# A change to a kernel

A Trainium2 kernel in raw Bass. Each change is traced through the code before it is run; then its result is given, and at the end why.

## The inputs

From the reference program:

~~~python
D_MODEL = 2048
BATCH = 1
SEQ = 512
DEPTH = 1
P_DIM = 256
CONV_CH = 1024
CONV_WIDTH = 31
ATTN_HEADS = 8
ATTN_HEAD_DIM = 64
ATTN_V_DIM = 2 * ATTN_HEAD_DIM
Q_BLOCK = 128
N_BRANCHES = 2
PEER_HEADS = 8
PEER_N_KEYS = 128
PEER_N_EXPERTS = PEER_N_KEYS * PEER_N_KEYS
PEER_KEY_DIM = 256
PEER_HALF = PEER_KEY_DIM // 2
PEER_TOPK = 16
TOKEN_BLOCK = 128
LN_EPS = 1e-5
ALPHA = (2.0 * DEPTH) ** 0.25
BETA = (8.0 * DEPTH) ** -0.25
COL_CONV = 2 * CONV_CH
COL_Q = ATTN_HEADS * 2 * ATTN_HEAD_DIM
COL_K = ATTN_HEADS * 2 * ATTN_HEAD_DIM
COL_V = ATTN_HEADS * ATTN_V_DIM
COL_GATE = N_BRANCHES * D_MODEL
IN_COLS = COL_CONV + COL_Q + COL_K + COL_V + COL_GATE
SPLITS = (COL_CONV, COL_CONV + COL_Q, COL_CONV + COL_Q + COL_K, COL_CONV + COL_Q + COL_K + COL_V)
kernel_name = "hybrid_conv_diffattn_peer_deepnorm"
~~~

The reference program's inputs, by name, type and shape:

~~~text
x: float32 [1, 512, 2048]
p: float32 [1, 1, 512, 256]
w_in: float32 [1, 2048, 9216]
b_gate: float32 [1, 4096]
conv_dw_w: float32 [1, 31, 1, 1024]
conv_dw_b: float32 [1, 1024]
conv_ln_g: float32 [1, 1024]
conv_ln_b: float32 [1, 1024]
conv_w_out: float32 [1, 1024, 2048]
attn_lambda_q1: float32 [1, 64]
attn_lambda_k1: float32 [1, 64]
attn_lambda_q2: float32 [1, 64]
attn_lambda_k2: float32 [1, 64]
attn_subln_g: float32 [1, 128]
attn_w_o: float32 [1, 1024, 2048]
w_out: float32 [1, 2048, 2048]
ln1_g: float32 [1, 2048]
ln1_b: float32 [1, 2048]
peer_w_q: float32 [1, 2048, 2048]
peer_sub_keys: float32 [1, 8, 2, 128, 128]
peer_u: float32 [1, 16384, 2048]
peer_v: float32 [1, 16384, 2048]
ln2_g: float32 [1, 2048]
ln2_b: float32 [1, 2048]
ple_w_proj: float32 [1, 256, 2048]
ple_w_gate: float32 [1, 2048, 2048]
ple_b_gate: float32 [1, 2048]
~~~

## The kernel

This version passes the check below. Parts that the changes do not touch are left out, as marked.

~~~python
from contextlib import ExitStack
import concourse.bass as bass
from concourse import mybir
P = 128
F32 = mybir.dt.float32
F32R = mybir.dt.float32r
U32 = mybir.dt.uint32
ALU = mybir.AluOpType
ACT = mybir.ActivationFunctionType
AX = mybir.AxisListType
D = 2048
T = 512
TT = T // P
KD = D // P
CH = 1024
NH = 8
W = 31
NK = 128
TOPK = 16
PH = 8
ALPHA = 2.0 ** 0.25
LAM0 = 0.2
EPS = 1e-5
# ... lines 24 to 41 left out
NB = B8 + 2 * U8
NU = NB // 2
AHEAD = 4
FIRST_GATE_TAIL = 3 * NH
TD = T - P
NX = 32
TU = TD - NX
NJ = P // NX
NP = PH * TOPK
NRT = 6
PRE = 8
SOFT = 3
POST = PRE + 8 * NRT
RING = 4
NXP = NP // NJ
NUP = NXP + NP
N_TOP, N_REST = 4, 4
NCAND = N_TOP * TOPK + (TOPK - N_TOP) * N_REST
V_ROWS = [(0, 0, 0, 1, 2, 2, 2, 2), (1, 1, 1, 2, 1, 2, 1, 2), (1, 2, 1, 2, 1, 2, 1, 2), (1, 2, 1, 2, 1, 2, 1, 2),
          (1, 1, 1, 2, 1, 1, 1, 2), (1, 2, 1, 2, 1, 2, 1, 2), (1, 1, 1, 1, 0, 0, 0, 0)]
V_EARLY, V_LOOPED, V_EVE, V_LAST = 4, 4, 5, 6
V_PER = sum(V_ROWS[V_LOOPED])
V_START = [sum(sum(r) for r in V_ROWS[:n]) for n in range(V_EARLY + 1)]
V_START += [V_START[V_LOOPED] + 10 * V_PER]
V_START += [V_START[V_EVE] + sum(V_ROWS[V_EVE])]
assert V_START[V_LAST] + sum(V_ROWS[V_LAST]) == NUP
assert V_START[V_LOOPED] % 4 == 0 and 2 * V_PER % 4 == 0 and V_START[V_EARLY - 1] >= NXP
NTG = 24
TILE_DOTS = [j % 4 != 3 for j in range(32)]
POST_DOTS = [j % 5 != 4 and j < 20 for j in range(4 * (64 - POST))]
assert sum(TILE_DOTS) == NTG and NTG * NRT + sum(POST_DOTS) == NUP and NTG % RING == 0
assert NTG < NXP <= 2 * NTG
PUTS = 3 * NP
PUT_ROW = [6 + 150 * j // PUTS for j in range(PUTS)]
SUM_BLOCKS = 200
PUT_HEADS = [(a, h) for h in range(7) for a in (0, 1)]
PUT_HEADS += [(2, 0), (0, 7), (2, 1), (1, 7)] + [(2, h) for h in range(2, 8)]
PUT_ORDER = [(a, h * TOPK + k) for a, h in PUT_HEADS for k in range(TOPK)]
assert sorted(PUT_ORDER) == [(a, n) for a in range(TD // P) for n in range(NP)]
LEAD = 2
DVE_LO = B5 + 4 * PRE
C_BIAS, C_LNG, C_LNB, C_SLOPE, NCPAR = W, W + 1, W + 2, W + 3, W + 5
V_LN1G, V_LN1B, V_LN2G, V_LN2B, V_PLEB, V_BG, V_SUB = 0, 16, 32, 48, 64, 80, 112
NPV = 113
def build(nc, ws, xT, pT, cpar, pvec, lamT, keysT, u_tab, v_tab, out):
    out2 = out.rearrange("b t d -> (b t) d")
    gate_sp = nc.dram_tensor("gate_spill", (2 * KD, P, T), F32).ap()
    eg_sp = nc.dram_tensor("expert_spill", (NK, P, 2, TU), F32).ap()
    eg_flat = eg_sp.rearrange("k p c (t o) -> (k p c t) o", o=1)
    with ExitStack() as ctx:
        def sem(name):
            return ctx.enter_context(nc.semaphore(name))
        KB = 1024
        base = 16512
        size = 212832 - 64
        ctx.enter_context(nc.sbuf_tensor("arena", [P, size // 4], F32))
        def at(name, offset, shape, dt=F32):
            n = 4
            for s in shape[1:]:
                n *= s
            assert offset + n <= size, (name, offset + n, size)
            return nc.alloc_sbuf_tensor_at(name, shape, dt, offset=base + offset)
        o_raw, o_whi, o_wlo, o_ahi, o_alo, o_r, o_s, o_c = [
            k * KB for k in (0, 16, 32, 48, 80, 112, 144, 176)]
# ... lines 106 to 127 left out
        def small(name, shape, dt=F32):
            n = 4
            for s in shape[1:]:
                n *= s
            t = at(name, c[0], shape, dt)
            c[0] += (n + 31) // 32 * 32
            return t
        ident = small("ident", [P, P])
        ones = small("ones", [P, P])
        iota = small("iota", [P, NK])
        par = small("par", [P, NH, NCPAR])
        pv = small("pv", [P, NPV])
        lamv = small("lamv", [64, 4])
        lamp = small("lamp", [64, 2])
        lame = small("lame", [P, 2])
        nlam = small("nlam", [P, 1])
        sub8 = small("sub8", [P, 1])
        eps = small("eps", [P, 1])
        gcol = small("gcol", [P, TD // P])
        sel = small("sel", [P, NX])
        o_phase = c[0]
        glu = small("glu", [P, W - 1 + T])
        sg = small("sg", [P, T])
        sc = small("sc", [P, 2, T])
        aN = small("aN", [P, T])
        cur = small("cur", [P, NCPAR])
        nmx = small("nmx", [P, 2])
        sums = small("sums", [P, 2])
        rcp = small("rcp", [P, 2])
        rl = small("rl", [P, 1])
        ssq = small("ssq", [P, TT])
        rms = small("rms", [P, TT])
        rrms = small("rrms", [P, TT])
        assert c[0] <= o_phase + 12 * KB
        acc = sc[:, 0]
        o_after_ln = o_phase + 12 * KB
        c[0] = o_after_ln
        gout = small("gout", [P, 2, T])
        on = small("on", [P, T])
        oTf = small("oTf", [P, T])
        junk = small("junk", [P, P])
        zero = small("zero", [P, TU])
        assert c[0] <= size
        c[0] = o_s
# ... lines 172 to 208 left out
        grcp = small("grcp", [P, TT * PH])
        assert c[0] <= o_s + 16 * KB
        c[0] = o_s + 16 * KB
        know = small("know", [P, 2, TT, PH, TOPK])
        bpos = small("bpos", [P, TT, PH, TOPK], U32)
        pick = small("pick", [P, 2, TT, PH, TOPK])
        gn = small("gn", [P, TT, PH, TOPK])
        pab = small("pab", [P, 4, 2 * NP], U32)
        assert c[0] <= o_c
        c[0] = o_after_ln
        pabf = small("pabf", [P, 4, 2 * NP])
        pij = small("pij", [P, 2, 2 * NP])
        term = small("term", [P, 2, 2 * NP])
        assert c[0] <= o_after_ln + 8 * KB
        c[0] = o_phase
        gd = small("gd", [P, NP])
        idf = small("idf", [P, NP])
        idx = small("idx", [P, NP], U32)
        hd = small("hd", [P, NP])
        xg = small("xg", [P, 2, NXP])
        hx = small("hx", [P, NXP])
        goff = small("goff", [P, TD // P, NP], U32)
        gval = small("gval", [P, TD // P, NP])
        o_route = c[0]
        gflat = small("gflat", [P, TD // P, NP])
        gone = small("gone", [P, TD // P, NP])
        same = small("same", [P, 3, NP])
        xsrc = small("xsrc", [P, 2, NP])
        c[0] = o_route
        hg = small("hg", [P, 2, 2, 2, TU])
        wt = small("wt", [P, 2, TU])
        o_route_end = c[0]
        c[0] = max(c[0], o_after_ln + 8 * KB)
        hst = small("hst", [P, 2, TU])
        msum2 = at("msum2", o_after_ln, [P, T])
        sqo = [sqe, at("sqo1", o_xr, [P, 2, T]), at("sqo2", o_after_ln + 4 * KB, [P, 2, T])]
        sqsum = [at("sqsum0", o_mt, [P, T]), at("sqsum1", o_mt, [P, T]), at("sqsum2", o_after_ln + 2 * KB, [P, T])]
        o_p = c[0]
        c[0] = o_p
        assert c[0] <= size
        c[0] = o_after_ln
        sig = small("sig", [P, 2, T])
        yT = small("yT", [P, 2, T])
        phi = at("phi", c[0], [P, 2, T], F32R)
        yn = small("yn", [P, 2, TT, P])
        assert c[0] >= o_p
        pin = at("pin", c[0], [P, 2, T])
        plo = small("plo", [P, 2, T], F32R)
        assert c[0] <= size
        ps = [ctx.enter_context(nc.psum_tensor(f"bank{i}", [P, T], F32)) for i in range(4)]
        quad = ctx.enter_context(nc.psum_tensor("quad", [P, D], F32))
# ... lines 260 to 293 left out
        evac2 = sem("evac2")
        gl_in = [sem("gl_in0"), sem("gl_in1")]
        mix_ok = sem("mix_ok")
        xr_in = [sem("xr_in0"), sem("xr_in1")]
        res_ok = sem("res_ok")
        keys_in = sem("keys_in")
        evac4 = sem("evac4")
        sc_full = sem("sc_full")
        sc_free = sem("sc_free")
        zero_out = sem("zero_out")
        soft_in = sem("soft_in")
        soft_exp = sem("soft_exp")
        offs_ok = sem("offs_ok")
        sum_ok = sem("sum_ok")
        put = [sem(f"put{a}") for a in range(TD // P)]
        evac5 = sem("evac5")
        gelu_out = [sem("gelu_out0"), sem("gelu_out1")]
        hg_first = [sem(f"hg_first{i}") for i in range(2)]
        hg_in = [sem(f"hg_in{i}") for i in range(2)]
        x1t_full = sem("x1t_full")
        x1e_full = sem("x1e_full")
        x1e_ok = sem("x1e_ok")
        x1t_ok = sem("x1t_ok")
        xsrc_ok = sem("xsrc_ok")
        xg_in = sem("xg_in")
        hx_ok = sem("hx_ok")
        hx_gelu = sem("hx_gelu")
        rows_used = sem("rows_used")
        rows_in = [sem(f"rows_in{i}") for i in range(RING)]
        dots_ok = sem("dots_ok")
        hd_gelu = sem("hd_gelu")
# ... lines 325 to 343 left out
        block = ctx.enter_context(nc.Block())
        @block.sync
        def _(sp):
            def load_unit(u, s):
                nxt = sp.snap(u + 2)
                for half in range(2):
                    sp.wait_ge(lo_done, 2 * u + (half + 1))
                    sp.dma_start(raw[:, s, half], ws[nxt, :, half]).then_inc(raw_in[2 * s + half], 16)
# ... lines 352 to 361 left out
            with sp.Fori(0, NK // 4) as i:
# ... lines 363 to 365 left out
                sp.dma_start(eg_sp[bass.ds(k4, 4), :, 1].rearrange("k p t -> p k t"),
                             zero[:].unsqueeze(1).broadcast_to((P, 4, TU))).then_inc(zero_out, 16)
            with sp.Fori(NK // 4, (U1 + U1T) // 2) as i:
                for s in range(2):
                    load_unit(2 * i + s, s)
            def load_gates(j, s):
                j = sp.snap(j)
                sp.dma_start(gl[:, s, 0], gate_sp[j]).then_inc(gl_in[s], 16)
                sp.dma_start(gl[:, s, 1], gate_sp[j + KD]).then_inc(gl_in[s], 16)
# ... lines 375 to 387 left out
            def load_x(j, s):
                j = sp.snap(j)
                sp.dma_start(xr[:, s], xT[:, j]).then_inc(xr_in[s], 16)
# ... lines 391 to 402 left out
            def expert_loads(first, n):
                with sp.Fori(0, n) as i:
                    for s in range(2):
                        load_unit(2 * i + first + (B4 // 2 + s), s)
            def load_hg(k, s):
                k2 = sp.snap(k * 2)
                sp.dma_start(hg[:, s], eg_sp[bass.ds(k2, 2)].rearrange("k p c t -> p k c t")
                             ).then_inc(hg_in[s], 16)
# ... lines 411 to 415 left out
            def group_loads(g, first=False, hg_pairs=4):
                for k in range(8):
                    if first and k == 1:
                        for s in range(2):
                            sp.wait_ge(gelu_out[s], 16 * U5 // 2)
                    load_unit(g * 8 + (B6 // 2 + k), k % 2)
                    if k % 2 == 1 and k // 2 < hg_pairs:
                        sp.wait_ge(wt_ok, g * 8 + (8 + k + 1))
                        load_hg(sp.snap(g * 4 + (6 + k // 2)), k // 2 % 2)
            group_loads(0, first=True)
            with sp.Fori(1, 14) as g:
                group_loads(g)
            group_loads(14, hg_pairs=2)
            for k in range(8):
                load_unit(B6 // 2 + 15 * 8 + k, k % 2)
            with sp.Fori(0, (U7 + U8) // 2 - 1) as i:
                for s in range(2):
                    load_unit(2 * i + (B7 // 2 + s), s)
            for s in range(2):
                sp.wait_ge(out_done[s], 16 * KD // 2)
        @block.gpsimd
        def _(pool):
            nc.gpsimd.memset(ones[:], 1.0)
            nc.gpsimd.memset(eps[:], EPS)
            nc.gpsimd.memset(zero[:], 0.0)
            nc.gpsimd.iota(gcol[:], [[P, TD // P]], base=TU, channel_multiplier=1,
                           allow_small_or_imprecise_dtypes=True)
            nc.gpsimd.memset(ident[:], 0.0)
            nc.gpsimd.memset(glu[:, 0:W - 1], 0.0)
            nc.gpsimd.iota(iota[:], [[1, NK]], base=0, channel_multiplier=0,
                           allow_small_or_imprecise_dtypes=True)
            nc.gpsimd.iota(nd[:], [[1, T]], base=-(T - P), channel_multiplier=-1,
                           allow_small_or_imprecise_dtypes=True)
            pool.drain()
            nc.gpsimd.affine_select(out=ident[:], in_=ident[:], compare_op=ALU.not_equal, fill=1.0,
                                    base=0, pattern=[[-1, P]], channel_multiplier=1)
            nc.gpsimd.affine_select(out=nd[:], in_=nd[:], compare_op=ALU.is_ge, fill=-1e30,
                                    base=T - P, pattern=[[-1, T]], channel_multiplier=1)
            pool.drain().then_inc(const_ok, 1)
            def lo_part(b, s):
                pool.wait_ge(hi_done, b + 1)
                nc.gpsimd.tensor_tensor(wlo[:, s], raw[:, s // 2, s % 2], whi[:, s].bitcast(F32),
                                        ALU.subtract).then_inc(lo_done, 1)
            def lo_parts(first, n):
                with pool.Fori(0, n // 4) as i:
                    for s in range(4):
                        lo_part(4 * i + (first + s), s)
            def sum_squares(i, n):
                for k in range(1, n, 2):
                    pool.wait_ge(ln[i]["sqr"], k + 1)
                    this = sqo[i][:, k // 2 % 2]
                    if k == 1:
                        ad = nc.gpsimd.tensor_copy(sqsum[i][:], this)
                    else:
                        pool.drain()
                        ad = nc.gpsimd.tensor_tensor(sqsum[i][:], sqsum[i][:], this, ALU.add)
                    ad.then_inc(ln[i]["sqr_sum"], 1)
            def spread_picks():
                pool.wait_ge(xsrc_ok, 1)
                for j in range(NJ):
                    pool.dma_start(xg[j * NX:(j + 1) * NX], xsrc[P - NX:P, :, j * NXP:(j + 1) * NXP]
                                   ).then_inc(xg_in, 16)
            def put_gate(a, n):
                if n == 0:
                    pool.wait_ge(zero_out, 16 * NK // 4)
                if n % TOPK == 0 and n:
                    pool.wait_ge(put[a], 16 * n)
                here = slice(0, min(P, TU - a * P))
                nc.gpsimd.indirect_dma_start(
                    eg_flat, bass.IndirectOffsetOnAxis(ap=goff[here, a, n:n + 1], axis=0),
                    gval[here, a, n:n + 1], None).then_inc(put[a], 16)
            def put_gates(n):
                these = [j for j in range(PUTS) if PUT_ROW[j] == n]
                if these:
                    pool.wait_ge(sum_ok, these[-1] + 1)
                for j in these:
                    put_gate(*PUT_ORDER[j])
            def gather_u():
                for n in range(NUP):
                    if n >= RING:
                        pool.wait_ge(rows_used, n - RING + 1)
                    if n == RING // 2:
                        pool.wait_ge(offs_ok, 1)
                    at_col = xg[:, 0, n:n + 1].bitcast(U32) if n < NXP else idx[:, n - NXP:n - NXP + 1]
                    nc.gpsimd.indirect_dma_start(
                        urows[:, n % RING], None, u_tab,
                        bass.IndirectOffsetOnAxis(ap=at_col, axis=0)).then_inc(rows_in[n % RING], 16)
                    put_gates(n)
            def first_gates():
                for a in range(TD // P):
                    pool.wait_ge(put[a], 16 * NP)
                for s in range(2):
                    pool.wait_ge(gelu_out[s], 16 * 6)
                for n in range(6):
                    if n >= 2:
                        pool.wait_ge(wt_ok, 2 * n - 2)
                    pool.dma_start(hg[:, n % 2], eg_sp[2 * n:2 * n + 2].rearrange("k p c t -> p k c t")
                                   ).then_inc(hg_first[n % 2], 16)
            def gather_v():
                pool.wait_ge(blk_done, B6)
                for n in range(NUP):
                    if n >= RING:
                        pool.wait_ge(rows_used, NUP + n - RING + 1)
                    at_col = xg[:, 0, n:n + 1].bitcast(U32) if n < NXP else idx[:, n - NXP:n - NXP + 1]
                    nc.gpsimd.indirect_dma_start(
                        vrows[:, n % RING], None, v_tab,
                        bass.IndirectOffsetOnAxis(ap=at_col, axis=0)).then_inc(rows_in[n % RING], 16)
            lo_parts(0, B4 + AHEAD)
            sum_squares(1, KD)
            lo_parts(B4 + AHEAD, DVE_LO - B4 - AHEAD)
            spread_picks()
            pool.wait_ge(xg_in, 16 * NJ)
            gather_u()
            first_gates()
            gather_v()
            pool.wait_ge(lo_done, B7)
            lo_parts(B7, AHEAD)
            sum_squares(2, KD)
            lo_parts(B7 + AHEAD, NB - B7 - AHEAD)
        @block.tensor
        def _(pe):
            def three(ps_out, hi, lo, xh, xl, first, last):
                pe.matmul(ps_out, hi, xh, start=first, stop=False)
                pe.matmul(ps_out, hi, xl, start=False, stop=False)
                return pe.matmul(ps_out, lo, xh, start=False, stop=last)
            def one_block(b, s, bank, half, wait_x=None, n=T):
                pe.wait_ge(lo_done, b + 1)
                for k in range(8):
                    kk = 8 * half + k
                    if wait_x is not None:
                        pe.wait_ge(wait_x, kk + 1)
                    t = slice(k * P, (k + 1) * P)
                    mm = three(ps[bank][:, 0:n], whi[:, s, t], wlo[:, s, t], ahi[:, kk, 0:n],
                               alo[:, kk, 0:n], kk == 0, kk == KD - 1)
                mm.then_inc(blk_done, 1)
            def norm_mean(i, total):
                pe.wait_ge(ln[i]["sum"], 1)
                pe.matmul(ps_x[:], ones[:], total[:], start=True, stop=True).then_inc(ln[i]["mean"], 1)
            def first_units(b, wait_x):
                for half in range(2):
                    pe.wait_ge(lo_done, b + half + 3)
                    for k in range(8):
                        pe.wait_ge(wait_x, 8 * half + k + 1)
                        t, kk = slice(k * P, (k + 1) * P), 8 * half + k
                        for u in range(2):
                            w = (b + 2 * u + half) % 4
                            mm = three(ps[u][:], whi[:, w, t], wlo[:, w, t], ahi[:, kk], alo[:, kk], kk == 0, kk == KD - 1)
                            if k == 7 and u == 0:
                                mm.then_inc(blk_done, 1)
                mm.then_inc(blk_done, 2)
            def norm_var(i, n):
                for k in range(0, n, 2):
                    pe.wait_ge(ln[i]["sqr"], k + 1)
                    pe.matmul(ps_o[:], ones[:], sqe[:, k // 2 % 2], start=(k == 0), stop=False
                              ).then_inc(ln[i]["sqr_used"], 1)
                pe.wait_ge(ln[i]["sqr_sum"], n // 2)
                pe.matmul(ps_o[:], ones[:], sqsum[i][:], start=False, stop=True).then_inc(ln[i]["sqr_used"], 1)
            def conv_var():
                pe.wait_ge(ln[0]["sqr_sum"], NH)
                pe.matmul(ps_o[:], ones[:], sqsum[0][:], start=True, stop=True).then_inc(ln[0]["sqr_used"], 1)
            pe.wait_ge(const_ok, 1)
            pe.wait_ge(lam_prod, 1)
            pe.matmul(ps_x[:, 0:2], ones[0:64, :], lamp[:], start=True, stop=True).then_inc(lam_sum, 1)
            def scores(h, b):
                if b == 0:
                    pe.wait_ge(evac1, 8 * h + 4)
                else:
                    pe.wait_ge(s_free, 4 * h + b)
                for m in range(2):
                    r = slice(64 * m, 64 * m + 64)
                    mm = pe.matmul(ps_s[m][:, 0:(b + 1) * P], qT[r, b * P:(b + 1) * P],
                                   kT[r, 0:(b + 1) * P], start=True, stop=True)
                mm.then_inc(s_full, 1)
            def turn_v(h):
                pe.wait_ge(evac1, 8 * h + 5)
                for k in range(TT):
                    mm = pe.transpose(ps_o[:, k * P:(k + 1) * P], vT[:, k * P:(k + 1) * P], ident[:])
                mm.then_inc(vtr_full, 1)
            def turn_a(h, b):
                pe.wait_ge(a_ok, 4 * h + b + 1)
                if b >= 2:
                    pe.wait_ge(aT_ok, 4 * h + b - 1)
                for k in range(b + 1):
                    mm = pe.transpose(ps_t[b % 2][:, k * P:(k + 1) * P], aN[:, k * P:(k + 1) * P], ident[:])
                mm.then_inc(t_full, 1)
            def weigh_v(h, b):
                if b == 0:
                    pe.wait_ge(vn_ok, h + 1)
                pe.wait_ge(aT_ok, 4 * h + b + 1)
                for k in range(b + 1):
                    mm = pe.matmul(ps_o[:, b * P:(b + 1) * P], aT[:, b % 2, k * P:(k + 1) * P],
                                   vn[:, k], start=(k == 0), stop=(k == b))
                if b == TT - 1:
                    mm.then_inc(o_full, 1)
            def turn_o(h):
                pe.wait_ge(on_ok, h + 1)
                for k in range(TT):
                    mm = pe.transpose(ps_x[:, k * P:(k + 1) * P], on[:, k * P:(k + 1) * P], ident[:])
                mm.then_inc(oT_full, 1)
            pe.wait_ge(setup_ok, 1)
            def head(h, first=False):
                for n in range(16):
                    if n % 2 == 0:
                        pe.wait_ge(evac1, 8 * h + n // 2 + 1)
                    one_block(16 * h + n, n % 4, n // 2 % 2, n % 2,
                              wait_x=x_pair if first and n < 2 else None)
                    if n == 4:
                        scores(h, 0)
# ... lines 624 to 659 left out
            def branch_unit(j, s, wait_x=False):
                for half, (xh, xl) in enumerate(((swhi, swlo), (oThi, oTlo))):
                    pe.wait_ge(lo_done, 2 * j + (B2 + half + 1))
                    for k in range(8):
                        if wait_x and half == 0:
                            pe.wait_ge(ln[0]["lo_ok"], k + 1)
                        t = slice(k * P, (k + 1) * P)
                        w = 2 * s + half
                        mm = three(ps[w][:], whi[:, w, t], wlo[:, w, t], xh[:, k], xl[:, k], k == 0, k == 7)
                    mm.then_inc(blk_done, 1)
# ... lines 670 to 677 left out
            def out_unit(j, s, first=False):
                if not first:
                    pe.wait_ge(res_ok, j - 1)
                for half in range(2):
                    one_block(2 * j + (B3 + half), 2 * s + half, s, half,
                              wait_x=mix_ok if first and s == 0 else None)
            pe.wait_ge(evac2, U2)
            out_unit(0, 0, first=True)
# ... lines 686 to 691 left out
            def key_scores(hc, s):
                pe.wait_ge(evac4, hc + 1)
                for a in range(TT):
                    mm = pe.matmul(ps_s[s][:, a * P:(a + 1) * P], qs[:, s, a * P:(a + 1) * P],
                                   keys[:, hc], start=True, stop=True)
                mm.then_inc(sc_full, 1)
            def query_pair(i, second=False):
                for s in range(2):
                    for half in range(2):
                        one_block(4 * i + (B4 + 2 * s + half), 2 * s + half, s, half)
                        if second and s == 0 and half == 0:
                            pe.wait_ge(sc_free, 1)
                            key_scores(0, 0)
                        if half == 0:
                            pe.wait_ge(sc_free, 2 * i + s)
                            key_scores(2 * i + (s - 1), 1 - s)
# ... lines 708 to 714 left out
            def expert_step(i):
                for s in range(2):
                    pe.wait_ge(evac5, i * 2 + (s + 1))
                    for half in range(2):
                        one_block(i * 4 + (B5 + 2 * s + half), 2 * s + half, s, half, n=TU)
# ... lines 720 to 734 left out
            def turn_rows():
                pe.wait_ge(yacc_ok, 1)
                pe.wait_ge(yx_used, 1)
                for q in range(4):
                    for k in range(4):
                        d = slice((4 * q + k) * P, (4 * q + k + 1) * P)
                        mm = pe.transpose(ps[4 + q][:, k * P:(k + 1) * P], yacc[:, d], ident[:])
                mm.then_inc(yacc_full, 1)
# ... lines 743 to 760 left out
            def sum_extra():
                pe.wait_ge(sel_ok, 1)
                pe.wait_ge(yx_ok, 1)
                for k in range(KD):
                    mm = pe.matmul(quad[:, k * NX:(k + 1) * NX], yx[:, k * P:(k + 1) * P], sel[:],
                                   start=True, stop=True)
                mm.then_inc(yx_full, 1)
# ... lines 768 to 775 left out
            def project(b, banks, free):
                pe.wait_ge(lo_done, b + 1)
                for j in range(4):
                    if free[j]:
                        pe.wait_ge(evac7, free[j])
                    for k in range(2):
                        t = slice((2 * j + k) * P, (2 * j + k + 1) * P)
                        mm = three(ps[banks[j]][:], whi[:, b % 4, t], wlo[:, b % 4, t],
                                   phi[:, k], plo[:, k], k == 0, k == 1)
                mm.then_inc(blk_done, 1)
# ... lines 786 to 792 left out
            def turn_y(m, s):
                pe.wait_ge(y_ok, m + 1)
                pe.wait_ge(yn_ok, m + 1)
                for a in range(TT):
                    mm = pe.transpose(ps_t[s][:, a * P:(a + 1) * P], yT[:, s, a * P:(a + 1) * P], ident[:])
                mm.then_inc(yT_full, 1)
            def ple_pair(i, second=False):
                for s in range(2):
                    pe.wait_ge(evac8, 2 * i + (s - 1))
                    for half in range(2):
                        one_block(4 * i + (B8 + 2 * s + half), 2 * s + half, s, half)
                        if second and s == 0:
                            pe.wait_ge(evac7, KD)
                            turn_y(half, half)
                        elif half == 0:
                            turn_y(2 * i + (s - 1), 1 - s)
# ... lines 809 to 817 left out
        def _(act):
            def hi_part(b, s, unit=None):
                nxt = b + AHEAD
                act.wait_ge(blk_done, b + 1)
                act.wait_ge(raw_in[s], unit)
                act.activation(whi[:, s], raw[:, s // 2, s % 2], ACT.Copy).then_inc(hi_done, 1)
            def step(b, s):
                hi_part(b, s, (b - s) * 4 + 32)
            def norm_squares(i, n, src):
                act.activation(std[:, 0:1], eps[:], ACT.Sqrt)
                for k in range(n):
# ... lines 829 to 831 left out
                    elif k >= 4:
                        act.wait_ge(ln[i]["sqr_sum" if k % 2 else "sqr_used"], k // 2 - 1)
                    to = sqe[:, k % 2] if i == 0 else (sqo[i] if k % 2 else sqe)[:, k // 2 % 2]
                    act.activation(to, src[:, k], ACT.Square).then_inc(ln[i]["sqr"], 1)
                act.wait_ge(ln[i]["sqr_used"], 1 if i == 0 else n // 2 + 1)
                act.activation(std[:], ps_o[:], ACT.Sqrt, bias=eps[:], scale=1.0 / (n * P)
                               ).then_inc(ln[i]["std_ok"], 1)
            def norm_affine(i, n, dst, hi, func, gain, bias, between=None):
                for k in range(n):
                    if between is not None:
                        between(k)
                    act.wait_ge(ln[i]["scaled"], k + 1)
                    act.activation(dst[:, k], nrm[:, k % 2], func, bias=bias(k), scale=gain(k)
                                   ).then_inc(ln[i]["affine"], 1)
                    act.drain()
                    act.activation(hi[:, k], dst[:, k], ACT.Copy).then_inc(ln[i]["hi_ok"], 1)
# ... lines 848 to 861 left out
            def softmax_exp(h, b):
                act.wait_ge(max_ok, 4 * h + b + 1)
                n = (b + 1) * P
                for m in range(2):
                    e = act.activation(sc[:, m, 0:n], sc[:, m, 0:n], ACT.Exp, bias=nmx[:, m:m + 1],
                                       accum_out=sums[:, m:m + 1])
                act.drain().then_inc(exp_ok, 1)
            def take_aT(h, b):
                act.wait_ge(t_full, 4 * h + b + 1)
                n = (b + 1) * P
                act.copy(aT[:, b % 2, 0:n], ps_t[b % 2][:, 0:n]).then_inc(aT_ok, 1)
            def take_gate(g, bank, slot):
                act.activation(gout[:, slot], ps[bank][:], ACT.Sigmoid, bias=pv[:, bass.ds(g + V_BG, 1)]
                               ).then_inc(evac1, 1)
                act.drain()
                act.dma_start(gate_sp[g], gout[:, slot]).then_inc(gate_out[slot], 16)
            def take_o(h):
                act.wait_ge(oT_full, h + 1)
                act.activation(oTf[:], ps_x[:], ACT.Copy, scale=sub8[:])
                act.drain()
                act.activation(oThi[:, h], oTf[:], ACT.Copy).then_inc(oT_hi, 1)
# ... lines 883 to 960 left out
            def expert_step(i, first=False):
                for s in range(4):
                    step(i * 4 + (B5 + s), s)
                    if s % 2 == 1:
                        u = s // 2
                        if not first:
                            act.wait_ge(gelu_out[u], i * 16)
                        act.activation(hst[:, u], ps[u][:, 0:TU], ACT.Gelu_apprx_tanh).then_inc(evac5, 1)
                        act.drain()
                        act.dma_start(eg_sp[i * 2 + u, :, 0], hst[:, u]).then_inc(gelu_out[u], 16)
            act.copy(x1e[:, :, TD:T].rearrange("p k (j t) -> p k j t", j=NJ),
                     res[:, :, TU:TD].unsqueeze(2).broadcast_to((P, KD, NJ, NX))).then_inc(x1e_ok, 1)
            expert_step(0, first=True)
            act.wait_ge(x1e_full, 1)
            act.copy(x1e[:, :, TD:T], quad[:].rearrange("p (k d) -> p k d", k=KD)).then_inc(x1e_ok, 1)
            expert_step(1)
            act.wait_ge(x1t_full, 1)
            act.copy(x1t[:, :, TD:T], quad[:].rearrange("p (k d) -> p k d", k=KD)).then_inc(x1t_ok, 1)
            with act.Fori(2, SOFT) as i:
                expert_step(i)
# ... lines 981 to 990 left out
            def cast_weights(g, k, q):
                act.wait_ge(wt_ok, g * 8 + (k + 1))
                act.activation(xwhi[q][:, k], wt[:, k % 2], ACT.Copy).then_inc(cast_ok, 1)
            def value_steps(g, q, last=False):
                for b in range(16):
                    step(g * 16 + (B6 + b), b % 4)
                    if b % 2 == 0 and not last:
                        if b == 0:
                            cast_weights(g + 1, 0, 1 - q)
                        if b < 14:
                            cast_weights(g + 1, b // 2 + 1, 1 - q)
# ... lines 1002 to 1006 left out
            def take_e(n, banks):
                for j in range(4):
                    act.wait_ge(blk_done, (B7 + 1, B7 + 2, B7 + 7, B7 + 8)[n])
                    act.copy(eT[:, 4 * n + j], ps[banks[j]][:]).then_inc(evac7, 1)
# ... lines 1011 to 1017 left out
            def take_y(m, s, first=False):
                act.wait_ge(yT_full, m + 1)
                if not first:
                    act.wait_ge(out_done[s], (m - s) * 8)
                act.copy(yn[:, s].rearrange("p a b -> p (a b)"), ps_t[s][:]).then_inc(yn_ok, 1)
                act.drain()
                act.dma_start(out2.rearrange("(a p) (j d) -> j p a d", p=P, d=P)[m], yn[:, s]
                              ).then_inc(out_done[s], 16)
            def ple_pair(i, first=False, last=False):
                for s in range(4):
# ... lines 1028 to 1035 left out
                    if s % 2 == 1:
                        u = s // 2
                        act.activation(sig[:, u], ps[u][:], ACT.Sigmoid,
                                       bias=pv[:, bass.ds(2 * i + (V_PLEB + u), 1)]).then_inc(evac8, 1)
            for s in range(2):
                if s == 0:
# ... lines 1042 to 1057 left out
        def _(dve):
# ... lines 1059 to 1074 left out
            def attention_weights(h, b):
# ... lines 1076 to 1082 left out
                dve.drain()
                dve.tensor_reduce(nmx[:], sc[:, :, 0:n], AX.X, ALU.max, negate=True).then_inc(max_ok, 1)
                dve.wait_ge(exp_ok, 4 * h + b + 1)
                dve.reciprocal(rcp[:], sums[:])
# ... lines 1087 to 1093 left out
                dve.scalar_tensor_tensor(aN[:, 0:n], sc[:, 0, 0:n], rcp[:, 0:1], sc[:, 1, 0:n],
                                         ALU.mult, ALU.add).then_inc(a_ok, 1)
            def o_low(h):
                dve.wait_ge(oT_hi, h + 1)
                dve.tensor_tensor(oTlo[:, h], oTf[:], oThi[:, h].bitcast(F32), ALU.subtract
                                  ).then_inc(oT_lo, 1)
# ... lines 1100 to 1133 left out
            def norm(i, n, src, after):
                dve.drain().then_inc(ln[i]["sum"], 1)
                dve.wait_ge(ln[i]["mean"], 1)
                for k in range(n):
                    dve.scalar_tensor_tensor(src[:, k], ps_x[:], -1.0 / (n * P), src[:, k],
                                             ALU.mult, ALU.add).then_inc(ln[i]["cent"], 1)
                if i == 0:
                    for k in range(n):
# ... lines 1142 to 1160 left out
            def after_conv(k):
                dve.tensor_tensor(swlo[:, k], conv[:, k], swhi[:, k].bitcast(F32), ALU.subtract
                                  ).then_inc(ln[0]["lo_ok"], 1)
            norm(0, NH, conv, after_conv)
            dve.wait_ge(zero_out, 16 * NK // 4)
            with dve.Fori(0, U2 // 2) as i:
                for s in range(2):
# ... lines 1168 to 1176 left out
                    dve.tensor_tensor(alo[:, 2 * i + s], mt[:], ahi[:, 2 * i + s].bitcast(F32),
                                      ALU.subtract).then_inc(mix_ok, 1)
            def residual_pair(i, first=False):
                for s in range(2):
                    dve.wait_ge(xr_in[s], 16 * i + 16)
                    dve.wait_ge(blk_done, 4 * i + (B3 + 2 * s + 2))
                    dve.scalar_tensor_tensor(res[:, 2 * i + s], xr[:, s], ALPHA, ps[s][:],
                                             ALU.mult, ALU.add).then_inc(res_ok, 1)
                    dve.drain()
                    if first and s == 0:
                        dve.tensor_copy(msum[:], res[:, 0])
                    else:
                        dve.tensor_tensor(msum[:], msum[:], res[:, 2 * i + s], ALU.add)
# ... lines 1190 to 1192 left out
            def after_ln1(k):
                dve.tensor_tensor(alo[:, k], res[:, k], ahi[:, k].bitcast(F32), ALU.subtract
                                  ).then_inc(ln[1]["lo_ok"], 1)
            norm(1, KD, res, after_ln1)
            def best16(vals, idx, a, b, free=None):
                for t in range(TT):
                    dve.max(vals[:, t, 0:8], a[:, t])
# ... lines 1200 to 1212 left out
            def add_pairs(first, n, m):
                at = first * TOPK
                dve.tensor_tensor(cand[:, :, at:at + n * m].rearrange("p t (a b) -> p t a b", a=n),
                                  top[:, 0, :, first:first + n].unsqueeze(3).broadcast_to((P, TT, n, m)),
                                  top[:, 1, :, 0:m].unsqueeze(2).broadcast_to((P, TT, n, m)), ALU.add)
# ... lines 1218 to 1302 left out
            dve.drain()
            dve.tensor_copy(goff[:].rearrange("p a n -> p (a n)"), gflat[:].rearrange("p a n -> p (a n)"))
            dve.drain().then_inc(offs_ok, 1)
            dve.wait_ge(xg_in, 16 * NJ)
            def lo_part(b, s):
                dve.wait_ge(hi_done, b + 1)
                dve.tensor_tensor(wlo[:, s], raw[:, s // 2, s % 2], whi[:, s].bitcast(F32),
                                  ALU.subtract).then_inc(lo_done, 1)
            def dot(n, m, s):
                dve.wait_ge(rows_in[s], 16 * m + 16)
                rows = urows[:, s].rearrange("p (k d) -> p k d", k=KD)
                dve.scalar_tensor_tensor(rows, rows, 1.0, x1t[:, :, TD:T], ALU.mult, ALU.mult,
                                         accum_out=hd[:, bass.ds(n, 1)]).then_inc(rows_used, 1)
            def extra_dot(n):
                dve.wait_ge(rows_in[n % RING], 16 * (n // RING) + 16)
                rows = urows[:, n % RING].rearrange("p (k d) -> p k d", k=KD)
                dve.scalar_tensor_tensor(rows, rows, 1.0, x1e[:, :, TD:T], ALU.mult, ALU.mult,
                                         accum_out=hx[:, n:n + 1]).then_inc(rows_used, 1)
                if n == NXP - 1:
                    dve.drain().then_inc(hx_ok, 1)
            def sum_gate(j):
                a, n = PUT_ORDER[j]
                here = slice(0, n // TOPK * TOPK + TOPK)
                dve.scalar_tensor_tensor(same[:, j % 3, here], gflat[:, a, here], gflat[:, a, n:n + 1], gone[:, a, here],
                                         ALU.is_equal, ALU.mult, accum_out=gval[:, a, n:n + 1]
                                         ).then_inc(sum_ok, 1)
            def sum_gates(block):
                dve.drain()
                for j in range(PUTS * block // SUM_BLOCKS, min(PUTS, PUTS * (block + 1) // SUM_BLOCKS)):
                    sum_gate(j)
            def expert_tile(t, extra=False):
                n = 0
                def next_dot():
                    nonlocal n
                    if extra and NTG * t + n < NXP:
                        extra_dot(NTG * t + n)
                    else:
                        dot(NTG * t + (n - NXP), NTG // RING * t + n // RING, n % RING)
                    n += 1
                for j, with_dot in enumerate(TILE_DOTS):
                    lo_part(32 * t + (DVE_LO + LEAD + j), (j + LEAD) % 4)
                    sum_gates(32 * t + j)
                    if with_dot:
                        next_dot()
# ... lines 1347 to 1367 left out
            def weights_product(g, k, ahead=False):
                s = k // 2 % 2
                dve.drain()
                if ahead:
                    dve.wait_ge(hg_first[s], g * 32 + 16 * (k // 4 + 1))
                else:
                    dve.wait_ge(hg_in[s], g * 32 + 16 * (k // 4 - 2))
                dve.tensor_tensor(wt[:, k % 2], hg[:, s, k % 2, 0], hg[:, s, k % 2, 1], ALU.mult).then_inc(wt_ok, 1)
            def weights_low(g, k, q):
                dve.wait_ge(cast_ok, g * 8 + (k - 7))
                dve.tensor_tensor(xwlo[q][:, k], wt[:, k % 2], xwhi[q][:, k].bitcast(F32), ALU.subtract
                                  ).then_inc(w_ok, 1)
            def weights_here(k):
                weights_product(0, k, ahead=True)
                dve.drain()
                dve.tensor_copy(xwhi[0][:, k], wt[:, k % 2])
                dve.drain()
                dve.tensor_tensor(xwlo[0][:, k], wt[:, k % 2], xwhi[0][:, k].bitcast(F32), ALU.subtract
                                  ).then_inc(w_ok, 1)
            def add_rows(r, m, s):
                dve.drain()
                dve.wait_ge(rows_in[s], 16 * m + (16 + 16 * NUP // RING))
                w = hd[:, bass.ds(r - NXP, 1)]
                dve.scalar_tensor_tensor(yacc[:], vrows[:, s], w, yacc[:], ALU.mult, ALU.add
                                         ).then_inc(rows_used, 1)
            def add_early(r):
                dve.drain()
                dve.wait_ge(rows_in[r % RING], 16 * (r // RING) + (16 + 16 * NUP // RING))
                n, rows = r % NXP, vrows[:, r % RING]
                y, w = (yx, hx[:, n:n + 1]) if r < NXP else (yacc, hd[:, n:n + 1])
                if n == 0:
                    dve.tensor_scalar(y[:], rows, w, None, ALU.mult).then_inc(rows_used, 1)
                else:
                    dve.scalar_tensor_tensor(y[:], rows, w, y[:], ALU.mult, ALU.add).then_inc(rows_used, 1)
                if r == NXP - 1:
                    dve.drain().then_inc(yx_ok, 1)
# ... lines 1404 to 1408 left out
            dve.wait_ge(blk_done, B6)
            dve.tensor_reduce(sel[:], ident[:].rearrange("p (j t) -> p t j", t=NX), AX.X, ALU.add).then_inc(sel_ok, 1)
            dve.wait_ge(hd_gelu, 1)
            dve.tensor_tensor(hd[:], hd[:], gd[:], ALU.mult)
            def add_values(g, q, kind, i=0):
# ... lines 1414 to 1420 left out
                for u in range(8):
# ... lines 1422 to 1460 left out
                    if last and u == 4:
                        dve.wait_ge(p_in, 16)
                        dve.tensor_copy(phi[:], pin[:])
                        dve.drain()
                        dve.tensor_tensor(plo[:], pin[:], phi[:].bitcast(F32), ALU.subtract).then_inc(p_ok, 1)
                    if last and u == 6:
                        dve.wait_ge(yacc_full, 1)
# ... lines 1468 to 1482 left out
            def after_ln2(k):
                dve.tensor_tensor(alo[:, k], res[:, k], ahi[:, k].bitcast(F32), ALU.subtract
                                  ).then_inc(ln[2]["lo_ok"], 1)
            norm(2, KD, res, after_ln2)
            with dve.Fori(0, U8 // 2) as i:
                for s in range(2):
                    dve.wait_ge(evac8, 2 * i + s + 1)
                    dve.tensor_tensor(sig[:, s], sig[:, s], eT[:, 2 * i + s], ALU.mult)
                    dve.drain()
                    dve.tensor_tensor(yT[:, s], sig[:, s], res[:, 2 * i + s], ALU.add).then_inc(y_ok, 1)
def kernel(**inputs):
    import numpy as np
# ... lines 1495 to 1497 left out
    def units(w):
        return w.reshape(2, 8, P, -1, P).transpose(3, 2, 0, 1, 4).reshape(-1, P, 2, 1024)
    win = units(a["w_in"][0])
    conv_v, conv_g = win[0:8], win[8:16]
    q, k, v, gates = win[16:24], win[24:32], win[32:40], win[40:72]
# ... lines 1503 to 1514 left out
    def chunks(x):
        return x.reshape(-1, P).T
# ... lines 1517 to 1532 left out
    order = ("ws", "xT", "pT", "cpar", "pvec", "lamT", "keysT", "u_tab", "v_tab")
    arrays = {n: np.ascontiguousarray(arrays[n]) for n in order}
    nc = bacc.Bacc("TRN2", target_bir_lowering=False, num_devices=1)
    args = [nc.dram_tensor(n, x.shape, F32, kind="ExternalInput").ap() for n, x in arrays.items()]
    args.append(nc.dram_tensor("y", (1, T, D), F32, kind="ExternalOutput").ap())
# ... lines 1538 to 1541 left out
~~~

## The check

Each version is built for the chip and then run in the instruction-level simulator with its race detector on. The run must end, and the outputs must be finite and agree with the reference within bounds. A version can fail by a data race, a semaphore race, a deadlock, NaN or inf, wrong values, a read of memory that it has not written, or a refusal by the build. The simulator fills memory that was never written with NaN and refuses most reads of bytes that still belong to an earlier tile.

## Change 1, to the kernel above

~~~diff
--- before.py
+++ after.py
@@ -71,13 +71,20 @@
 POST_DOTS = [j % 5 != 4 and j < 20 for j in range(4 * (64 - POST))]
 assert sum(TILE_DOTS) == NTG and NTG * NRT + sum(POST_DOTS) == NUP and NTG % RING == 0
 assert NTG < NXP <= 2 * NTG
-PUTS = 3 * NP
+LAST = TD // P - 1
+LANES = TU - LAST * P
+MOVES = LANES // NX
+NPL = NP * LANES // P
+assert LANES % NX == 0 and NP - NPL == NX and LANES + NX == P
+SUM_HEADS = [(a, h) for h in range(PH) for a in range(LAST + 1)]
+SUM_ORDER = [(a, h * TOPK + k) for a, h in SUM_HEADS for k in range(TOPK)]
+SUMS = len(SUM_ORDER)
+SUM_BLOCKS = 150
+PUT_ORDER = [(a, n) for a, n in SUM_ORDER if a < LAST] + [(LAST, n) for n in range(NPL)]
+PUTS = len(PUT_ORDER)
+PUT_SUM = [SUMS if a == LAST else SUM_ORDER.index((a, n)) + 1 for a, n in PUT_ORDER]
+TILE_PUTS = [NP] * LAST + [NPL]
 PUT_ROW = [6 + 150 * j // PUTS for j in range(PUTS)]
-SUM_BLOCKS = 200
-PUT_HEADS = [(a, h) for h in range(7) for a in (0, 1)]
-PUT_HEADS += [(2, 0), (0, 7), (2, 1), (1, 7)] + [(2, h) for h in range(2, 8)]
-PUT_ORDER = [(a, h * TOPK + k) for a, h in PUT_HEADS for k in range(TOPK)]
-assert sorted(PUT_ORDER) == [(a, n) for a in range(TD // P) for n in range(NP)]
 LEAD = 2
 DVE_LO = B5 + 4 * PRE
 C_BIAS, C_LNG, C_LNB, C_SLOPE, NCPAR = W, W + 1, W + 2, W + 3, W + 5
@@ -227,8 +234,8 @@
         hd = small("hd", [P, NP])
         xg = small("xg", [P, 2, NXP])
         hx = small("hx", [P, NXP])
-        goff = small("goff", [P, TD // P, NP], U32)
-        gval = small("gval", [P, TD // P, NP])
+        gates = small("gates", [P, 2, TD // P, NP])
+        goff, gval = gates[:, 0].bitcast(U32), gates[:, 1]
         o_route = c[0]
         gflat = small("gflat", [P, TD // P, NP])
         gone = small("gone", [P, TD // P, NP])
@@ -306,6 +313,7 @@
         offs_ok = sem("offs_ok")
         sum_ok = sem("sum_ok")
         put = [sem(f"put{a}") for a in range(TD // P)]
+        packed = sem("packed")
         evac5 = sem("evac5")
         gelu_out = [sem("gelu_out0"), sem("gelu_out1")]
         hg_first = [sem(f"hg_first{i}") for i in range(2)]
@@ -478,17 +486,23 @@
             def put_gate(a, n):
                 if n == 0:
                     pool.wait_ge(zero_out, 16 * NK // 4)
-                if n % TOPK == 0 and n:
+                if n % TOPK == 0 and n and a < LAST:
                     pool.wait_ge(put[a], 16 * n)
-                here = slice(0, min(P, TU - a * P))
                 nc.gpsimd.indirect_dma_start(
-                    eg_flat, bass.IndirectOffsetOnAxis(ap=goff[here, a, n:n + 1], axis=0),
-                    gval[here, a, n:n + 1], None).then_inc(put[a], 16)
+                    eg_flat, bass.IndirectOffsetOnAxis(ap=goff[:, a, n:n + 1], axis=0),
+                    gval[:, a, n:n + 1], None).then_inc(put[a], 16)
+            def pack_last():
+                for r in range(MOVES):
+                    pool.dma_start(gates[LANES:P, :, LAST, r * NX:(r + 1) * NX],
+                                   gates[r * NX:(r + 1) * NX, :, LAST, NPL:NP]).then_inc(packed, 16)
+                pool.wait_ge(packed, 16 * MOVES)
             def put_gates(n):
                 these = [j for j in range(PUTS) if PUT_ROW[j] == n]
                 if these:
-                    pool.wait_ge(sum_ok, these[-1] + 1)
+                    pool.wait_ge(sum_ok, max(PUT_SUM[j] for j in these))
                 for j in these:
+                    if PUT_ORDER[j] == (LAST, 0):
+                        pack_last()
                     put_gate(*PUT_ORDER[j])
             def gather_u():
                 for n in range(NUP):
@@ -503,7 +517,7 @@
                     put_gates(n)
             def first_gates():
                 for a in range(TD // P):
-                    pool.wait_ge(put[a], 16 * NP)
+                    pool.wait_ge(put[a], 16 * TILE_PUTS[a])
                 for s in range(2):
                     pool.wait_ge(gelu_out[s], 16 * 6)
                 for n in range(6):
@@ -1321,14 +1335,14 @@
                 if n == NXP - 1:
                     dve.drain().then_inc(hx_ok, 1)
             def sum_gate(j):
-                a, n = PUT_ORDER[j]
-                here = slice(0, n // TOPK * TOPK + TOPK)
+                a, n = SUM_ORDER[j]
+                here = slice(0, NP if a == LAST else n // TOPK * TOPK + TOPK)
                 dve.scalar_tensor_tensor(same[:, j % 3, here], gflat[:, a, here], gflat[:, a, n:n + 1], gone[:, a, here],
                                          ALU.is_equal, ALU.mult, accum_out=gval[:, a, n:n + 1]
                                          ).then_inc(sum_ok, 1)
             def sum_gates(block):
                 dve.drain()
-                for j in range(PUTS * block // SUM_BLOCKS, min(PUTS, PUTS * (block + 1) // SUM_BLOCKS)):
+                for j in range(SUMS * block // SUM_BLOCKS, min(SUMS, SUMS * (block + 1) // SUM_BLOCKS)):
                     sum_gate(j)
             def expert_tile(t, extra=False):
                 n = 0
~~~

### Trace

1. The diff, hunk by hunk:
 - Constants: new `LAST`, `LANES`, `MOVES`, `NPL`, `SUM_HEADS`, `SUM_ORDER`, `SUMS`, `PUT_SUM` and `TILE_PUTS`; changed `PUT_ORDER`, `PUTS` and `SUM_BLOCKS`; `PUT_HEADS` is removed.
 - Buffers: `goff` and `gval` become views of one tile, `gates`.
 - Semaphores: `packed` is added.
 - Pool: `put_gate` uses all lanes and drops the head wait for tile 2. `pack_last` adds three SBUF to SBUF DMAs. `put_gates` waits by `PUT_SUM`, and `first_gates` by `TILE_PUTS`.
 - DVE: `sum_gate` follows `SUM_ORDER` and spans 128 columns for tile 2. `sum_gates` spreads over 150 blocks.

2. Constants. TD=384, TU=352, NX=32 and NP=128, so LAST=2, LANES=96, MOVES=3 and NPL=96. The assertions read 96%32=0, 128-96=32 and 96+32=128; all hold. SUMS = 8*3*16 = 384. PUTS = 256+96 = 352. The last `PUT_ROW` is 6+150*351//352 = 155, below NUP=160, so every put is issued within `gather_u`. The first row is 6, after the `offs_ok` wait at n=2.

3. Space and views. `gates` takes 2*3*128*4 = 3072 bytes, the old 1536+1536, so `o_route` does not move. `gates[:, 0].bitcast(U32)` has shape [P,3,128], and its two later dims merge, so the copy into `goff[:].rearrange("p a n -> p (a n)")` stays legal. A bitcast slice as an index column already occurs as `xg[:, 0, n:n + 1].bitcast(U32)`. The offsets are written under the U32 view before `offs_ok`.

4. Are all sums issued? `sum_gates(32 * t + j)` covers 192 blocks over six tiles. Block 0 does sums 0..1, block 1 does 2..4, and block 149 ends at 384*150//150 = 384. At block 150 the range is 384 to min(384, ...), which is empty, and later starts above 384 are empty too. Any further calls in the omitted lines would be empty as well.

5. Does `same[:, j%3]` suffer from the higher rate? 384/150=2.56, so a block holds at most three consecutive j, which take three different slots. The `dve.drain()` at the start of each block separates it from the previous one. The wide tile-2 range 0:128 fits `same`, `gflat` and `gone`, each NP wide.

6. Can Pool and DVE block each other? Pool at row n has issued gathers 0..n before it waits on `sum_ok`. DVE then reaches the block of dot n+1, whose `sum_gates` precedes the dot.
 - Row 6: puts 0..2 need sum 3. Dot 7 is at block 9, where 384*10//150 = 25 sums are out.
 - Row 60: puts with 150j//352=54 are j=127..129. Put 129 is 48*4+1, so it needs 194. Put 127 needs 48*3+31+1=176. Dot 61 is at block 81, giving 384*82//150 = 209.
 - Row 114: put 255 needs 48*7+31+1 = 368. Dot 115 is at block 153, after all 384.
 - Row 115: 150*256//352=109, so put 256, which is (2,0), is here and needs 384. Block 149 is preceded by 112 dots, which need rows 0..111 only, all issued.
 The DVE `lo_part` waits hang on ACT's `hi_done`, and the printed ACT and PE expert lines have no wait on a Pool put. No cycle appears.

7. Does `max(PUT_SUM[...])` cover each put? For tiles 0 and 1 the value is index+1 in the order DVE issues. Each `sum_gate` increments at its own completion, and the Trainium skill's PSUM page says DVE queues are strict FIFO and that engine-attached updates fire on completion. The value of put j is therefore written. Tile 2 waits for 384, which only all sums can reach.

8. `pack_last`. For r=0 the source is lanes 0:32, columns 96:128, both planes; the destination is lanes 96:128, columns 0:32. For r=1 lanes 32:64 go to columns 32:64, and for r=2 lanes 64:96 go to 64:96. Sources and destinations are disjoint, and all 96 columns on lanes 96..127 are filled. Partitions come from dim 0 only, and both sides are 32x2x32 float32, so the U32 bits are copied with no cast. DVE has finished writing the tile (sum 384, `offs_ok`). Tile-0 and tile-1 puts still in flight read other columns. Each move adds 16 to `packed` and Pool waits for 48, the full total, before put (2,0), so partial counts from different moves cannot satisfy it.

9. What does each tile-2 put write? Put n, lane p<96, writes token 256+p, pick n. Lane 96+i at n=32r+c holds token 256+32r+i, pick 96+c. Together: 96*96+32*96 = 12288 = 96*128, every pick of every valid token once. The offset already contains its token through `gcol`, whose base is TU. The former out-of-range offsets of lanes 96..127 (t of 352 and above) are overwritten before use, so an unsliced lane range does not leave its row.

10. Duplicate destinations. One token can pick the same expert in two heads. For tiles 0 and 1 the later head carries the larger prefix sum, and `pool.wait_ge(put[a], 16 * n)` remains; their n ascends, so the wait means all n earlier puts. For tile 2 the wait is gone. Can a stale prefix land last? `here` is now 0:NP, so `gval` for either duplicate is the sum of `gone` over equal `gflat` across all heads, with identical operands in identical order. Both writes carry the same bits. The packed lanes also allow a duplicate inside one DMA. The Trainium skill's DMA page says indices should be unique because a repeated row keeps one writer's data; with equal data the surviving value is right. What stays open is whether a detector that resolves indirect addresses would report two equal unordered writes to DRAM. The code does not settle it.

11. Other DRAM users of `eg_sp`. Put (2,0) still waits `zero_out`, and every later tile-2 put follows it. `first_gates` waits 16*128, 16*128 and 16*96, matching the issued counts. Those waits precede the `hg` loads over `gflat`, `gone` and `same`, whose last reader finished by sum 384. `gates` lies below `o_route` and is not overlaid.

12. Outstanding puts. Up to 96 tile-2 puts have no head wait, but they come two or three per row, between gathers held by `rows_used`. The Trainium skill warns of too many Pool descriptors for the carveout, but gives no count that decides this case.

13. Weighing. Counts, views, pacing and coverage agree, and no certain fault was found. The riskiest access is the unordered tile-2 scatter with repeated destinations; `slice(0, NP if a == LAST else ...)` makes its values equal. A reported DRAM race there is the main residual risk. The forecast is a pass.

Verdict before the run: it passes the check (chance of passing: 77 in 100).

### Result

The version failed with a data race.

~~~text
RaceCondition: Single-core race (core 0)
WRITE(expert_spill) without proper synchronization with prior op WRITE(expert_spill) that updates put2 to 128, but this WRITE only waited on put2 >= 0. Both are SDMA packets (numbered per (queue, engine) ring, over the whole run, in the order their producers registered them): prior is packet #389 on SWDGE queue 0 (qPoolDynamic) engine 5; current is packet #394 on SWDGE queue 0 (qPoolDynamic) engine 13: different SDMA engines of one queue, and nothing but a waited semaphore orders packets across engines. Remedy: wait the earlier DMA's semaphore before issuing the later one, or keep every packet [cut]
Prior Instruction I-2476 :  PL DMACopy out=[dt.float32@expert_spill_set:[[1, 11534336], [1, 1]]] in=[dt.float32@gates_142_set+647:[[768, 128], [1, 1]], dt.uint32@gates_142_set+263:[[768, 128], [1, 1]], R[Pool_last_index_2474]] queue=qPoolDynamic mode=Copy oob_is_err=True cce_op=AluOpType.bypass single_packet=False ant_dge_precooked=False  update:S[put2]+=16
Current Instruction I-2493 :  PL DMACopy out=[dt.float32@expert_spill_set:[[1, 11534336], [1, 1]]] in=[dt.float32@gates_142_set+651:[[768, 128], [1, 1]], dt.uint32@gates_142_set+267:[[768, 128], [1, 1]], R[Pool_last_index_2491]] queue=qPoolDynamic mode=Copy oob_is_err=True cce_op=AluOpType.bypass single_packet=False ant_dge_precooked=False  update:S[put2]+=16
~~~

## Trying a fix

Step 10 left this race open; its same-expert-in-two-heads case is only half of it. Offsets 647 and 651 are 384+256+n, so the prior write is put (2,7), raising put2 to 128, and the current one is (2,11), which waited only for put2 >= 0. The removed wait would not separate them: both lie in columns 0..15. `pack_last` put picks 96..127, heads 6 and 7, on lanes 96..127 beside head 0, so a token can repeat an expert within 16 columns or one DMA. A repair can give each group of puts one head, then restore the wait between groups. Moving picks 12..15 of every head into columns 4r..4r+3 does that with 96 puts. A wait before every put would leave duplicates inside one DMA.

~~~diff
--- before.py
+++ after.py
@@ -75,5 +75,8 @@
 LANES = TU - LAST * P
 MOVES = LANES // NX
-NPL = NP * LANES // P
+KEEP = TOPK * LANES // P
+MOVED = TOPK - KEEP
+NPL = PH * KEEP
+assert MOVES * MOVED == KEEP
 assert LANES % NX == 0 and NP - NPL == NX and LANES + NX == P
 SUM_HEADS = [(a, h) for h in range(PH) for a in range(LAST + 1)]
@@ -81,5 +84,6 @@
 SUMS = len(SUM_ORDER)
 SUM_BLOCKS = 150
-PUT_ORDER = [(a, n) for a, n in SUM_ORDER if a < LAST] + [(LAST, n) for n in range(NPL)]
+PUT_ORDER = [(a, n) for a, n in SUM_ORDER if a < LAST]
+PUT_ORDER += [(LAST, h * TOPK + k) for h in range(PH) for k in range(KEEP)]
 PUTS = len(PUT_ORDER)
 PUT_SUM = [SUMS if a == LAST else SUM_ORDER.index((a, n)) + 1 for a, n in PUT_ORDER]
@@ -487,6 +491,6 @@
                 if n == 0:
                     pool.wait_ge(zero_out, 16 * NK // 4)
-                if n % TOPK == 0 and n and a < LAST:
-                    pool.wait_ge(put[a], 16 * n)
+                if n % TOPK == 0 and n:
+                    pool.wait_ge(put[a], 16 * (n // TOPK) * TILE_PUTS[a] // PH)
                 nc.gpsimd.indirect_dma_start(
                     eg_flat, bass.IndirectOffsetOnAxis(ap=goff[:, a, n:n + 1], axis=0),
@@ -494,7 +498,10 @@
             def pack_last():
                 for r in range(MOVES):
-                    pool.dma_start(gates[LANES:P, :, LAST, r * NX:(r + 1) * NX],
-                                   gates[r * NX:(r + 1) * NX, :, LAST, NPL:NP]).then_inc(packed, 16)
-                pool.wait_ge(packed, 16 * MOVES)
+                    for c in range(2):
+                        to = gates[LANES:P, c, LAST, :].rearrange("p (h k) -> p h k", k=TOPK)
+                        src = gates[r * NX:(r + 1) * NX, c, LAST, :].rearrange("p (h k) -> p h k", k=TOPK)
+                        pool.dma_start(to[:, :, r * MOVED:(r + 1) * MOVED],
+                                       src[:, :, KEEP:TOPK]).then_inc(packed, 16)
+                pool.wait_ge(packed, 16 * 2 * MOVES)
             def put_gates(n):
                 these = [j for j in range(PUTS) if PUT_ROW[j] == n]
~~~

Each group of 12 tile-2 puts now holds picks of one head, whose 16 experts differ for a token, and waits for 192 per earlier head, the exact issued total. The three moved column ranges fill columns 0..11 of each head, so 12288 picks remain covered by 96 puts. New risks are the six strided moves, with 32x8 short runs each, and their wait for 96; the views have three dims, and sources and destinations are disjoint. A pass is likely. Chance of passing: 88 in 100.

The patched version passed the check.

The run confirms that the patched version has no reported race; it was not run on a chip. The patch cures the fault: duplicates now fall only between heads, behind a wait. It gives up tile 2's puts without head waits and needs six moves instead of three. Before the patch, head 6's picks lay beside heads 0, 2 and 4, and head 7's beside heads 1, 3 and 5; the text above the patch puts both beside head 0. That a token's 16 experts in one head differ is likely, resting on left-out lines. With the waits back, tile 2's wide `here` is probably surplus; no run tested that.

## Why change 1 failed

The deciding rule is the message's own: different SDMA engines of one queue are ordered by nothing but a waited semaphore. The Trainium skill's DMA page says the same, and equal data is no exception to it.

Before the change, each tile-2 lane held one token and each window of 16 columns held one head. A token's picks within one head should be distinct, so duplicates could occur only between windows, where `pool.wait_ge(put[a], 16 * n)` stood. The change removed both protections for tile 2: the wait, and the rule of one head to a window.

On a chip the failing version probably does no harm (not run). Tile 2 sums over `NP` columns, so duplicates carry equal bits, and the skill says an index repeated within one DMA keeps one writer's data.

The trace in hindsight. Step 10 went wrong. It saw that "For tile 2 the wait is gone", then argued "Both writes carry the same bits" and left the detector's view open, and step 13 forecast a pass on it. The check lists a data race as a failure and states no exception for equal values. Step 10 itself had two writes to one DRAM word with no wait between them, which was enough.

It also met the packed lanes only as "a duplicate inside one DMA". Lane 96+i at n=7 and n=11 holds picks 103 and 107 of token 256+i, whose picks 7 and 11 go out on lane i in the same two puts. So a duplicate can also lie in two puts of one window, where the old head wait would not have helped.

The counts in steps 2, 4, 6 and 9 hold on recount. Step 12's descriptor worry showed in neither run, but the patched version has its head waits back, so its pass does not test 96 tile-2 puts with no head wait.

To carry over. When a scatter drops its waits or repacks lanes, list which indices can now repeat between unwaited DMAs or inside one DMA. Equal data may spare the result, but this race check reports the unordered writes of unwaited DMAs all the same.
